# A change to a kernel

A Trainium2 kernel in Tile for eight cores. Each change is traced through the code before it is run; then its result is given, and at the end why.

## The reference

~~~python
import math
import jax, jax.numpy as jnp
from jax import lax
import numpy as np
D_MODEL = 2048
BATCH = 1
SEQ = 256
DEPTH = 2
N_MIXERS = 2
POOL_WINDOWS = (2, 4, 8, 16)
N_POOL_GROUPS = len(POOL_WINDOWS)
POOL_GROUP = D_MODEL // N_POOL_GROUPS
RET_HEADS = 8
RET_QK_DIM = D_MODEL
RET_V_DIM = 2 * D_MODEL
RET_HEAD_QK = RET_QK_DIM // RET_HEADS
RET_HEAD_V = RET_V_DIM // RET_HEADS
RET_CHUNK = 128
ROPE_BASE = 10000.0
D_FF = 4 * D_MODEL
N_POOL_LAYERS = (DEPTH + 1) // 2
N_RET_LAYERS = DEPTH // 2
EPS = 1e-6
ADA_SCALE = 0.5
kernel_name = 'hybrid_pool_retention_adaln_trunk'
def rmsnorm(x, g):
    xf = x.astype(jnp.float32)
    y = xf * lax.rsqrt(jnp.mean(xf * xf, axis=-1, keepdims=True) + EPS)
    return (y * g.astype(jnp.float32)).astype(x.dtype)
def modulate(h, shift, scale):
    return h * (1 + scale[:, None, :]) + shift[:, None, :]
def pool_mixer(h, w_grp, ls):
    B, S, D = h.shape
    hf = h.astype(jnp.float32)
    cs = jnp.concatenate([jnp.zeros((B, 1, D), jnp.float32), jnp.cumsum(hf, axis=1)], axis=1)
    t = jnp.arange(S)
    outs = []
    for gi, w in enumerate(POOL_WINDOWS):
        lo_c, hi_c = gi * POOL_GROUP, (gi + 1) * POOL_GROUP
        cs_g = cs[:, :, lo_c:hi_c]
        lo = jnp.maximum(t + 1 - w, 0)
        cnt = (t + 1 - lo).astype(jnp.float32)
        mean = (cs_g[:, 1:] - cs_g[:, lo]) / cnt[None, :, None]
        outs.append(mean - hf[:, :, lo_c:hi_c])
    p = jnp.stack(outs, axis=2).astype(h.dtype)
    y = jnp.einsum('bsgc,gcd->bsgd', p, w_grp).reshape(B, S, D)
    return y * ls
def rotary(x, pos):
    d = x.shape[-1]
    inv = ROPE_BASE ** (-jnp.arange(0, d, 2, dtype=jnp.float32) / d)
    ang = pos.astype(jnp.float32)[:, None] * inv[None, :]
    cos = jnp.cos(ang)[None, :, None, :]
    sin = jnp.sin(ang)[None, :, None, :]
    x1, x2 = x[..., 0::2], x[..., 1::2]
    return jnp.stack([x1 * cos - x2 * sin, x1 * sin + x2 * cos], axis=-1).reshape(x.shape)
def retention(h, w_in, w_out):
    B, S, _ = h.shape
    H, dk, dv, C = RET_HEADS, RET_HEAD_QK, RET_HEAD_V, RET_CHUNK
    n = S // C
    proj = h @ w_in
    q, k, v, g = jnp.split(proj, [RET_QK_DIM, 2 * RET_QK_DIM, 2 * RET_QK_DIM + RET_V_DIM], axis=-1)
    pos = jnp.arange(S)
    q = rotary(q.reshape(B, S, H, dk).astype(jnp.float32), pos)
    k = rotary(k.reshape(B, S, H, dk).astype(jnp.float32), pos) * (dk ** -0.5)
    v = v.reshape(B, S, H, dv).astype(jnp.float32)
    gamma = 1.0 - 2.0 ** (-5.0 - jnp.arange(H, dtype=jnp.float32))
    log_g = jnp.log(gamma)
    j = jnp.arange(C, dtype=jnp.float32)
    diff = j[:, None] - j[None, :]
    intra = jnp.where(diff[None] >= 0, jnp.exp(jnp.maximum(diff, 0.0)[None] * log_g[:, None, None]), 0.0)
    q_dec = jnp.exp((j[None, :] + 1.0) * log_g[:, None])[None, :, :, None]
    k_dec = jnp.exp((C - 1.0 - j[None, :]) * log_g[:, None])[None, :, :, None]
    chunk_dec = jnp.exp(C * log_g)[None, :, None, None]
    def to_chunks(a):
        return a.reshape(B, n, C, H, a.shape[-1]).transpose(1, 0, 3, 2, 4)
    def step(state, inp):
        qc, kc, vc = inp
        scores = jnp.einsum('bhid,bhjd->bhij', qc, kc) * intra[None]
        inner = jnp.einsum('bhij,bhje->bhie', scores, vc)
        cross = jnp.einsum('bhid,bhde->bhie', qc * q_dec, state)
        new_state = chunk_dec * state + jnp.einsum('bhjd,bhje->bhde', kc * k_dec, vc)
        return new_state, inner + cross
    state0 = jnp.zeros((B, H, dk, dv), jnp.float32)
    _, y = lax.scan(step, state0, (to_chunks(q), to_chunks(k), to_chunks(v)))
    y = y.transpose(1, 0, 3, 2, 4).reshape(B, S, H, dv)
    mu = jnp.mean(y, axis=-1, keepdims=True)
    var = jnp.mean((y - mu) ** 2, axis=-1, keepdims=True)
    y = ((y - mu) * lax.rsqrt(var + EPS)).reshape(B, S, RET_V_DIM).astype(h.dtype)
    return (jax.nn.silu(g) * y) @ w_out
def sq_relu_mlp(h, w1, w2):
    a = jax.nn.relu(h @ w1)
    return (a * a) @ w2
def setup_float32(seed: int = 0) -> dict:
    key = jax.random.key(0)
    ks = jax.random.split(key, 13)
    D = D_MODEL
    nrm = jax.random.normal
    x = nrm(ks[0], (BATCH, SEQ, D), jnp.float32)
    c = nrm(ks[1], (BATCH, D), jnp.float32)
    ada_w = nrm(ks[2], (DEPTH, 2, D, 3 * D), jnp.float32) * (ADA_SCALE * D ** -0.5)
    ada_b = nrm(ks[3], (DEPTH, 2, 3 * D), jnp.float32) * 0.02
    norm_g = 1.0 + 0.05 * nrm(ks[4], (DEPTH, 2, D), jnp.float32)
    pool_w = nrm(ks[5], (N_POOL_LAYERS, N_POOL_GROUPS, POOL_GROUP, POOL_GROUP), jnp.float32) * POOL_GROUP ** -0.5
    pool_scale = 1.0 + 0.1 * nrm(ks[6], (N_POOL_LAYERS, D), jnp.float32)
    ret_w_in = nrm(ks[7], (N_RET_LAYERS, D, 2 * RET_QK_DIM + 2 * RET_V_DIM), jnp.float32) * D ** -0.5
    ret_w_out = nrm(ks[8], (N_RET_LAYERS, RET_V_DIM, D), jnp.float32) * RET_V_DIM ** -0.5
    mlp_w1 = nrm(ks[9], (DEPTH, D, D_FF), jnp.float32) * D ** -0.5
    mlp_w2 = nrm(ks[10], (DEPTH, D_FF, D), jnp.float32) * D_FF ** -0.5
    final_g = 1.0 + 0.05 * nrm(ks[11], (D,), jnp.float32)
    return {'x': x, 'c': c, 'ada_w': ada_w, 'ada_b': ada_b, 'norm_g': norm_g,
            'pool_w': pool_w, 'pool_scale': pool_scale, 'ret_w_in': ret_w_in, 'ret_w_out': ret_w_out,
            'mlp_w1': mlp_w1, 'mlp_w2': mlp_w2, 'final_g': final_g}
def reference_float32(x, c, ada_w, ada_b, norm_g, pool_w, pool_scale, ret_w_in, ret_w_out, mlp_w1, mlp_w2, final_g):
    cond = jax.nn.silu(c)
    for i in range(DEPTH):
        mod = jnp.einsum('bd,sdk->bsk', cond, ada_w[i]) + ada_b[i]
        shift_t, scale_t, gate_t = jnp.split(mod[:, 0], 3, axis=-1)
        shift_m, scale_m, gate_m = jnp.split(mod[:, 1], 3, axis=-1)
        h = modulate(rmsnorm(x, norm_g[i, 0]), shift_t, scale_t)
        if i % N_MIXERS == 0:
            y = pool_mixer(h, pool_w[i // N_MIXERS], pool_scale[i // N_MIXERS])
        else:
            y = retention(h, ret_w_in[i // N_MIXERS], ret_w_out[i // N_MIXERS])
        x = x + gate_t[:, None, :] * y
        h = modulate(rmsnorm(x, norm_g[i, 1]), shift_m, scale_m)
        x = x + gate_m[:, None, :] * sq_relu_mlp(h, mlp_w1[i], mlp_w2[i])
    return rmsnorm(x, final_g)
_drawn_inputs = setup_float32
def setup_float32(seed=0):
    import zlib
    import numpy as np
    out = dict(_drawn_inputs(seed))
    spreads = {}
    factors = {}
    for name, (base, spread) in spreads.items():
        noise = np.random.default_rng([zlib.crc32(name.encode()), seed]).standard_normal(out[name].shape)
        drawn = base * np.exp(spread * noise) if base else spread * noise
        out[name] = __import__('jax').numpy.asarray(drawn.astype(out[name].dtype))
    for name, factor in factors.items():
        out[name] = (out[name] * factor).astype(out[name].dtype)
    return out
def setup_inputs():
    return {k: jnp.asarray(v).astype(jnp.bfloat16) for k, v in setup_float32(0).items()}
def reference(**inputs):
    out = reference_float32(**{k: v.astype(jnp.float32) for k, v in inputs.items()})
    return jax.tree.map(lambda v: v.astype(jnp.bfloat16), out)
~~~

## The kernel

This version passes the check below.

~~~python
import numpy as np
import ml_dtypes
import concourse.bass as bass
import concourse.tile as tile
from concourse import mybir
BF = mybir.dt.bfloat16
F32 = mybir.dt.float32
ACT = mybir.ActivationFunctionType
ALU = mybir.AluOpType
ALL = [list(range(8))]
EPS = 1e-6
NSEND = 18
PIECES = 4
def input_shard_spec():
    cores = ("core_a", "core_b", "hbm")
    return {
        "pool_w": (None, ("core_a", "core_b"), None, "hbm"),
        "x": (None, None, ("core_a", "core_b")),
        "mlp_w1": (None, None, cores),
        "mlp_w2": (None, cores, None),
        "ret_w_out": (None, cores, None),
    }
def pool_tables():
    out = np.zeros((4, 256, 256), np.float32)
    for g, w in enumerate((2, 4, 8, 16)):
        for t in range(256):
            lo = max(t + 1 - w, 0)
            out[g, lo : t + 1, t] = 1.0 / (t + 1 - lo)
        out[g] -= np.eye(256, dtype=np.float32)
    return out.reshape(4 * 256, 256).astype(ml_dtypes.bfloat16)
def rope_tables():
    d = 256
    inv = 10000.0 ** (-np.arange(0, d, 2, dtype=np.float32) / d)
    ang = np.arange(256, dtype=np.float32)[None, :] * inv[:, None].astype(np.float32)
    return np.stack([np.cos(ang), np.sin(ang)], axis=1).astype(np.float32)
def decay_tables():
    gamma = 1.0 - 2.0 ** (-5.0 - np.arange(8, dtype=np.float64))
    lg = np.log(gamma)
    i = np.arange(128)
    diff = (i[None, :] - i[:, None]).astype(np.float64)
    near = np.where(diff[None] >= 0, np.exp(np.maximum(diff, 0)[None] * lg[:, None, None]), 0.0)
    far = np.exp((diff + 128.0)[None] * lg[:, None, None])
    return (np.stack([near, far], axis=2) / 16.0).astype(np.float32).reshape(8 * 128, 256)
def kernel(tc: tile.TileContext, ins: dict, outs: list) -> None:
    nc = tc.nc
    V, S, PE, SP = nc.vector, nc.scalar, nc.tensor, nc.sync
    out = outs[0]
    x_in, c_in, ada_w, ada_b = ins["x"], ins["c"], ins["ada_w"], ins["ada_b"]
    w_in = ins["ret_w_in"]
    t_pool = nc.inline_tensor(pool_tables(), name="t_pool")
    t_rope = nc.inline_tensor(rope_tables(), name="t_rope")
    t_decay = nc.inline_tensor(decay_tables(), name="t_decay")
    t_eye = nc.inline_tensor(np.eye(128, dtype=np.float32), name="t_eye")
    pid_v = nc.vector.partition_id()
    with (
        tc.sbuf_pool(name="wp", bufs=15) as wp,
        tc.sbuf_pool(name="one", bufs=1) as one,
        tc.sbuf_pool(name="two", bufs=2) as two,
        tc.psum_pool(name="pm", bufs=4) as pm,
        tc.psum_pool(name="pa", bufs=2) as pa,
        tc.psum_pool(name="psm", bufs=2) as psm,
    ):
        PAY = 264
        ss0_all = one.tile([128, 8, 2], F32, name="ss0_all")
        a_all = one.tile([128, 8, 2], F32, name="a_all")
        every = [one.tile([128, 8, PAY], BF, name=f"every{c}") for c in range(2)]
        rcv = [one.tile([128, 8, PAY], BF, name=f"rcv{c}") for c in range(2)]
        buffers = [ss0_all[:], a_all[:], every[0][:], every[1][:], rcv[0][:], rcv[1][:]]
        with (
            tc.collective(replica_groups=ALL, shared_outs=buffers, sems=NSEND + 2) as cc,
            tc.manual_schedule(engines={mybir.EngineType.PE, mybir.EngineType.SP, mybir.EngineType.DVE, mybir.EngineType.Activation}),
        ):
            sends, order = [], []
            def settle(upto):
                while sends and len(sends) > upto:
                    slot, src = sends.pop(0)
                    cc.wait_inc(
                        slot,
                        nc.gpsimd.remote_dma_broadcast_local_sem_inc,
                        acquire_for_writing=[src],
                        block_collective=True,
                    )
            slots = iter(cc.sems[2:])
            def send(dst, src, **pattern):
                settle(1)
                there, here = next(slots), cc.sems[len(order) % 2]
                order.append(here)
                inc = cc.remote_dma_broadcast_einops(dst, src, remote_sem=there, local_sem=here, **pattern)
                cc.wait_inc(there, inc, acquire=[dst])
                sends.append((here, src))
            def gather(dst, src):
                send(dst, src, repeat="R p f -> S p R f")
            def scatter(dst, src):
                send(dst, src, rearrange="R p S f -> S p R f")
            bulk = []
            depth = 4
            def bulk_dma(dst, src):
                d = SP.dma_start(out=dst, in_=src)
                if len(bulk) >= depth:
                    tc.add_manual_dep(
                        d.ins,
                        bulk[-depth].ins.name,
                        mybir.DependencyInfo(mybir.DependencyClass.Sync, mybir.DependencyReason.DATA),
                        reason="short DMA queues",
                    )
                bulk.append(d)
            def load(dst, src, k):
                step = max(k // PIECES, 1)
                for q in range(0, k, step):
                    bulk_dma(dst[:, q : q + step, :], src(slice(q, q + step)))
                    if small:
                        d, f = small.pop(0)
                        SP.dma_start(out=d, in_=f)
            ct = one.tile([128, 16], BF, name="ct")
            S.dma_start(out=ct[:], in_=c_in[0].rearrange("(p k) -> p k", k=16))
            xg = one.tile([128, 2, 512], BF, name="xg", tag="sg0")
            S.dma_start(out=xg[:], in_=x_in[0].rearrange("(a p) d -> p a d", p=128))
            eye = one.tile([128, 128], F32, name="eye")
            S.dma_start(out=eye[:], in_=t_eye[:])
            pw = one.tile([128, 4, 256], BF, name="pw", tag="rope")
            SP.dma_start(out=pw[:], in_=ins["pool_w"][0, 0].rearrange("(k p) d -> p k d", p=128))
            pid = SP.partition_id()
            mine = bass.ds(pid * 256, 256)
            rows = one.tile([16, 256], BF, name="rows")
            rows2 = one.tile([2, 256], BF, name="rows2")
            pmat = one.tile([128, 2, 256], BF, name="pmat", tag="vT1")
            xo = one.tile([128, 2, 256], BF, name="xo")
            small = [
                (rows[0:12, :], ada_b[:].rearrange("i s (a d) -> (i s a) d", a=3)[:, mine]),
                (rows[12:16, :], ins["norm_g"][:].rearrange("i s d -> (i s) d")[:, mine]),
                (pmat[:], t_pool[bass.ds((pid // 2) * 256, 256), :].rearrange("(a p) t -> p a t", p=128)),
                (rows2[0:1, :], ins["pool_scale"][:, mine]),
                (rows2[1:2, :], ins["final_g"][:].rearrange("(o d) -> o d", o=1)[:, mine]),
                (xo[:], x_in[0].rearrange("(a p) d -> p a d", p=128)[:, :, bass.ds((pid % 2) * 256, 256)]),
            ]
            table = S.preload_act_table_set("natural_log_exp_and_others")
            def load_ada(i, s, part):
                w = wp.tile([128, 16, 256], BF, name="w")
                src = ada_w[i, s].rearrange("(p k) n -> p k n", k=16)
                load(w, lambda q: src[:, q, bass.ds(pid * 256 + part * 2048, 256)], 16)
                ada[i, s, part] = w
            def load_cols(src, first, width=256):
                k = src.shape[0] // 128
                w = wp.tile([128, k, width], BF, name="w")
                load(w, lambda q: src.rearrange("(k p) n -> p k n", p=128)[:, q, bass.ds(first, width)], k)
                return w
            SHIFT, SCALE, GATE = 0, 1, 2
            ada = {}
            load_ada(0, 0, SCALE)
            load_ada(0, 0, GATE)
            load_ada(0, 1, SCALE)
            W1, W2 = {}, {}
            load_ada(0, 1, SHIFT)
            W1[0] = [load_cols(ins["mlp_w1"][0], m * 256) for m in range(4)]
            W2[0] = [load_cols(ins["mlp_w2"][0], m * 512, 512) for m in range(4)]
            load_ada(0, 1, GATE)
            load_ada(1, 0, SCALE)
            wq = load_cols(w_in[0], pid * 256)
            load_ada(1, 0, SHIFT)
            wk = load_cols(w_in[0], pid * 256 + 2048)
            rope = one.tile([128, 2, 256], F32, name="rope", tag="rope")
            SP.dma_start(out=rope[:], in_=t_rope[:])
            decay = one.tile([128, 2, 128], F32, name="decay")
            SP.dma_start(out=decay[:], in_=t_decay[bass.ds(pid * 128, 128), :].rearrange("p (a t) -> p a t", a=2))
            wv = [load_cols(w_in[0], pid * 512 + (4096 + 256 * m)) for m in range(2)]
            depth = 3
            wg = [load_cols(w_in[0], pid * 512 + (8192 + 256 * m)) for m in range(2)]
            load_ada(1, 0, GATE)
            load_ada(1, 1, SCALE)
            wo = [load_cols(ins["ret_w_out"][0], m * 1024, 1024) for m in range(2)]
            load_ada(1, 1, SHIFT)
            W1[1] = [load_cols(ins["mlp_w1"][1], m * 256) for m in range(4)]
            W2[1] = [load_cols(ins["mlp_w2"][1], m * 512, 512) for m in range(4)]
            load_ada(1, 1, GATE)
            eyeb = one.tile([128, 128], BF, name="eyeb")
            V.tensor_copy(eyeb[:], eye[:])
            onesf = one.tile([128, 128], F32, name="onesf")
            V.memset(onesf[:], 1.0)
            ones1 = one.tile([128, 1], BF, name="ones1")
            V.memset(ones1[:], 1.0)
            meanb = one.tile([128, 128], BF, name="meanb")
            V.memset(meanb[:], 1.0 / 512.0)
            epsc = one.tile([128, 1], F32, name="epsc")
            V.memset(epsc[:], EPS)
            cond = one.tile([128, 16], BF, name="cond")
            ce = one.tile([128, 16], F32, name="ce")
            first = S.activation(ce[:], ct[:], ACT.Exp, scale=-1.0)
            tc.add_manual_dep(
                first.ins,
                table.ins.name,
                mybir.DependencyInfo(mybir.DependencyClass.NoSync, mybir.DependencyReason.DATA),
                reason="one table set holds every function used",
            )
            V.tensor_scalar(ce[:], ce[:], 1.0, None, op0=ALU.add)
            V.reciprocal(ce[:], ce[:])
            V.tensor_tensor(cond[:], ce[:], ct[:], op=ALU.mult)
            ss0 = one.tile([128, 2], F32, name="ss0")
            for a in range(2):
                junk = two.tile([128, 512], F32, name="junk", bufs=2, tag="rot")
                S.activation(junk[:], xg[:, a, :], ACT.Square, accum_out=ss0[:, a : a + 1])
            gather(ss0_all[:], ss0[:])
            def rstd_of(dst, parts, axis, count=2048.0):
                V.reduce_sum(dst, parts, axis=axis)
                S.activation(dst, dst, ACT.Ln, scale=1.0 / count, bias=epsc[:])
                S.activation(dst, dst, ACT.Exp, scale=-0.5)
            rs0 = one.tile([128, 2], F32, name="rs0")
            rstd_of(rs0[:], ss0_all[:].rearrange("p r a -> p a r"), mybir.AxisListType.X, 4096.0)
            xn = one.tile([128, 2, 512], BF, name="xn", tag="sg1")
            for a in range(2):
                V.tensor_scalar(xn[:, a, :], xg[:, a, :], rs0[:, a : a + 1], None, op0=ALU.mult)
            cols = one.tile([128, 2, 18], F32, name="cols")
            def to_columns(src, first, n):
                for h in range(2):
                    pt = psm.tile([128, 18], BF, name="small")
                    PE.transpose(pt[:, 0:n], src[:, h * 128 : (h + 1) * 128], eyeb[0:n, 0:n])
                    V.tensor_copy(cols[:, h, first : first + n], pt[:, 0:n])
            def g_col(i, s):
                return cols[:, :, 12 + 2 * i + s]
            mods = {}
            def mod(i, s, part, rows_first=None):
                w = ada[i, s, part]
                ps = pa.tile([128, 2], F32, name="at")
                for h in range(2):
                    for k in range(16):
                        PE.matmul(ps[:, h : h + 1], w[:, k, h * 128 : (h + 1) * 128], cond[:, k : k + 1], start=k == 0, stop=k == 15)
                if rows_first:
                    to_columns(*rows_first)
                m = one.tile([128, 2], F32, name=f"mod{i}{s}{part}")
                V.tensor_tensor(m[:], ps[:], cols[:, :, (2 * i + s) * 3 + part], op=ALU.add)
                if part == SCALE:
                    V.scalar_tensor_tensor(m[:], m[:], 1.0, g_col(i, s), op0=ALU.add, op1=ALU.mult)
                mods[i, s, part] = m
            mod(0, 0, SCALE, (rows, 0, 16))
            gather(a_all[:], mods[0, 0, SCALE][:])
            a_grp = one.tile([128, 2, 2], F32, name="a_grp")
            V.tensor_copy(a_grp[:], a_all[:, bass.ds((pid_v // 2) * 2, 2), :])
            pT = one.tile([128, 4, 256], BF, name="pT", tag="vT0")
            for k in range(4):
                pp = pm.tile([128, 256], F32, name="mm")
                for a in range(2):
                    PE.matmul(pp[:], xn[:, a, k * 128 : (k + 1) * 128], pmat[:, a, :], start=a == 0, stop=a == 1)
                sc = a_grp[:, k // 2, k % 2 : k % 2 + 1]
                if k % 2:
                    S.activation(pT[:, k, :], pp[:], ACT.Copy, scale=sc)
                else:
                    V.tensor_scalar(pT[:, k, :], pp[:], sc, None, op0=ALU.mult)
            mod(0, 0, GATE, (rows2, 16, 2))
            gl = one.tile([128, 2], F32, name="gl")
            V.tensor_tensor(gl[:], mods[0, 0, GATE][:], cols[:, :, 16], op=ALU.mult)
            xT = one.tile([128, 2, 256], F32, name="xT")
            for h in range(2):
                px = psm.tile([128, 256], BF, name="small")
                for a in range(2):
                    PE.transpose(px[:, a * 128 : (a + 1) * 128], xo[:, a, h * 128 : (h + 1) * 128], eyeb[:])
                if h:
                    S.activation(xT[:, h, :], px[:], ACT.Copy)
                else:
                    V.tensor_copy(xT[:, h, :], px[:])
            for h in range(2):
                py = pm.tile([128, 256], F32, name="mm")
                for k in range(4):
                    PE.matmul(py[:], pw[:, k, h * 128 : (h + 1) * 128], pT[:, k, :], start=k == 0, stop=k == 3)
                V.scalar_tensor_tensor(xT[:, h, :], py[:], gl[:, h : h + 1], xT[:, h, :], op0=ALU.mult, op1=ALU.add)
            xcur = {c: xT[:, :, c * 128 : (c + 1) * 128] for c in range(2)}
            def bcast2(ap, n):
                return ap.rearrange("p (o f) -> p o f", o=1).broadcast_to([128, n, 128])
            def hi_lo(dst, ps):
                V.tensor_copy(dst[:, 0:1], ps)
                V.tensor_tensor(dst[:, 1:2], ps, dst[:, 0:1], op=ALU.subtract)
            squares, pays = {}, {}
            def square(c):
                squares[c] = two.tile([128, 2, 128], BF, name="sq")
                S.activation(squares[c][:], xcur[c], ACT.Square)
            def sum_sq(c):
                ps = psm.tile([128, 1], F32, name="small")
                for h in range(2):
                    PE.matmul(ps[:], squares[c][:, h, :], ones1[:], start=h == 0, stop=h == 1)
                return ps
            def fill_x(c, i, s, shift):
                square(c)
                pay = pays[c] = two.tile([128, PAY], BF, name="pay")
                for h in range(2):
                    V.tensor_scalar(pay[:, h * 130 : h * 130 + 128], xcur[c][:, h, :], mods[i, s, SCALE][:, h : h + 1], None, op0=ALU.mult)
                nc.gpsimd.memset(pay[:, 128:130], 0.0)
                nc.gpsimd.memset(pay[:, 258:264], 0.0)
                if shift:
                    V.tensor_copy(pay[:, 128:259:130], mods[i, s, SHIFT][:])
            def send_x(c):
                ps = sum_sq(c)
                hi_lo(pays[c][:, 260:262], ps[:])
                gather(every[c][:], pays[c][:])
            rb = {}
            diag = {}
            def sum_squares(c):
                ssum = two.tile([128, 1], F32, name="ssum")
                V.reduce_sum(ssum[:], every[c][:, :, 260:262], axis=mybir.AxisListType.XY)
                diag[c] = two.tile([128, 128], F32, name="diag")
                V.tensor_scalar(diag[c][:], eye[:], ssum[:], None, op0=ALU.mult)
            def find_rb(c):
                if c not in diag:
                    sum_squares(c)
                pb = psm.tile([128, 128], F32, name="small")
                PE.matmul(pb[:], onesf[:], diag.pop(c)[:], start=True, stop=True)
                rb[c] = two.tile([128, 128], F32, name="rb")
                S.activation(rb[c][:], pb[:], ACT.Ln, scale=1.0 / 2048.0, bias=epsc[:])
                S.activation(rb[c][:], rb[c][:], ACT.Exp, scale=-0.5)
            def moving(c, k, bias):
                o = (k % 2) * 130
                return every[c][:, k // 2, o : o + (129 if bias else 128)]
            open_ps = {}
            def project(c, w, cols_of, biases=None, first=0, new=False, part=None):
                bias = biases is not None
                ps = open_ps.pop(c) if part == 1 else pm.tile([128, 2, 256], F32, name="mm")
                n = 129 if bias else 128
                for b in range(2) if part is None else (part,):
                    for k in range(16):
                        PE.matmul(ps[:, b, 0:n], w[:, k, cols_of(b)], moving(c, k, bias), start=k == 0, stop=k == 15)
                    if new and b == 0:
                        find_rb(c)
                if part == 0:
                    open_ps[c] = ps
                    return
                if bias:
                    V.tensor_copy(biases[:, first : first + 2], ps[:, :, 128])
                t = two.tile([128, 2, 128], F32, name="t", bufs=5)
                V.tensor_tensor(t[:], ps[:, :, 0:128], bcast2(rb[c][:], 2), op=ALU.mult)
                return t
            blk = lambda b: slice(b * 128, (b + 1) * 128)
            snd = {}
            def take_shift():
                V.tensor_copy(every[0][:, :, 128:259:130], every[1][:, :, 128:259:130])
            def out_group(c, g, w_tiles, per_tile, kk, rhs, between=None):
                if g == 0:
                    snd[c] = two.tile([128, 8, 256], BF, name="snd")
                for half in range(2):
                    if half and between:
                        between()
                    ps = pm.tile([128, 2, 128], F32, name="mm")
                    for d in range(2):
                        j = g * 4 + half * 2 + d
                        w = w_tiles[j // per_tile]
                        for k in range(kk):
                            PE.matmul(ps[:, d, :], w[:, k, blk(j % per_tile)], rhs(k), start=k == 0, stop=k == kk - 1)
                    flat = ps[:].rearrange("p a b -> p (a b)")
                    if half:
                        V.tensor_copy(snd[c][:, 2 * g + 1, :], flat)
                    else:
                        S.activation(snd[c][:, 2 * g, :], flat, ACT.Copy)
                if g == 3:
                    scatter(rcv[c][:, :, 0:256], snd[c][:])
            def add_parts(c, gate):
                pr = psm.tile([128, 2, 128], F32, name="small")
                for r in range(8):
                    PE.matmul(pr[:].rearrange("p a b -> p (a b)"), eyeb[:], rcv[c][:, r, 0:256], start=r == 0, stop=r == 7)
                xnew = two.tile([128, 2, 128], F32, name="xnew", bufs=4)
                for h in range(2):
                    V.scalar_tensor_tensor(xnew[:, h, :], pr[:, h, :], gate[:, h : h + 1], xcur[c][:, h, :], op0=ALU.mult, op1=ALU.add)
                xcur[c] = xnew[:]
            def activate(c, t, hT, bias, m):
                r = two.tile([128, 2, 128], F32, name="r")
                for b in range(2):
                    S.activation(r[:, b, :], t[:, b, :], ACT.Relu, bias=bias[:, 2 * m + b : 2 * m + b + 1])
                V.tensor_tensor(hT[c][:, 2 * m : 2 * m + 2, :], r[:], r[:], op=ALU.mult)
            mod(0, 1, SCALE)
            for c in range(2):
                fill_x(c, 0, 1, False)
            send_x(0)
            bias = one.tile([128, 8], F32, name="bias0")
            hT = {c: two.tile([128, 8, 128], BF, name="hT") for c in range(2)}
            mod(0, 1, SHIFT)
            V.tensor_copy(pays[1][:, 128:259:130], mods[0, 1, SHIFT][:])
            send_x(1)
            warm = pa.tile([128, 128], F32, name="at")
            for _ in range(30):
                PE.matmul(warm[:], eyeb[:], eyeb[:], start=True, stop=True)
            for m in range(4):
                t0 = project(0, W1[0][m], blk, None if m < 2 else bias, 2 * m, m == 0)
                t1 = project(1, W1[0][m], blk, bias if m < 2 else None, 2 * m, m == 0)
                if m == 0:
                    take_shift()
                activate(0, t0, hT, bias, m)
                activate(1, t1, hT, bias, m)
            def w2_group(i, c, g, between=None):
                out_group(c, g, W2[i], 4, 8, lambda k: hT[c][:, k, :], between)
            for g in range(4):
                w2_group(0, 0, g)
            w2_group(0, 1, 0)
            mod(0, 1, GATE)
            add_parts(0, mods[0, 1, GATE])
            def scale_next():
                mod(1, 0, SCALE)
                fill_x(0, 1, 0, False)
            w2_group(0, 1, 1, scale_next)
            w2_group(0, 1, 2, lambda: send_x(0))
            w2_group(0, 1, 3)
            bq = one.tile([128, 12], F32, name="bq")
            nbg = one.tile([128, 4], F32, name="nbg")
            qk, vn, sg, sT, vT = {}, {}, {}, {}, {}
            even_odd = lambda b: slice(b, 256, 2)
            def rotate(c, n, t):
                cs = rope[:, :, c * 128 : (c + 1) * 128]
                for b in range(2):
                    S.activation(t[:, b, :], t[:, b, :], ACT.Identity, bias=bq[:, 2 * n + b : 2 * n + b + 1])
                p = two.tile([128, 2, 2, 128], F32, name="rot", bufs=2, tag="rot")
                for f in range(2):
                    V.tensor_tensor(p[:, f], t[:], bcast2(cs[:, f, :], 2), op=ALU.mult)
                o = one.tile([128, 2, 128], BF, name=f"qk{c}{n}")
                nc.gpsimd.tensor_tensor(o[:, 0, :], p[:, 0, 0, :], p[:, 1, 1, :], op=ALU.subtract)
                nc.gpsimd.tensor_tensor(o[:, 1, :], p[:, 1, 0, :], p[:, 0, 1, :], op=ALU.add)
                qk[c, n] = o
            def values_of(c, m, t):
                if c not in vT:
                    vT[c] = one.tile([128, 4, 128], BF, name=f"vT{c}", tag=f"vT{c}")
                for b in range(2):
                    S.activation(vT[c][:, 2 * m + b, :], t[:, b, :], ACT.Identity, bias=bq[:, 4 + 2 * m + b : 5 + 2 * m + b])
            tq = project(0, wq, even_odd, new=True)
            mod(1, 0, SHIFT)
            add_parts(1, mods[0, 1, GATE])
            fill_x(1, 1, 0, True)
            project(0, wk, even_odd, part=0)
            send_x(1)
            tk = project(0, wk, even_odd, part=1)
            tv = project(0, wv[0], blk)
            t = project(1, wq, even_odd, bq, 0, True)
            take_shift()
            rotate(0, 0, tq)
            rotate(1, 0, t)
            t = project(1, wk, even_odd, bq, 2)
            rotate(0, 1, tk)
            rotate(1, 1, t)
            t = project(1, wv[0], blk, bq, 4)
            values_of(0, 0, tv)
            values_of(1, 0, t)
            def flip_v(c):
                pv = psm.tile([128, 4, 128], BF, name="small")
                for m in range(4):
                    PE.transpose(pv[:, m, :], vT[c][:, m, :], eyeb[:])
                vn[c] = one.tile([128, 4, 128], BF, name=f"vn{c}")
                V.tensor_copy(vn[c][:], pv[:])
            def silu(c, m, t, halves=(0, 1)):
                if m == 0:
                    sg[c] = one.tile([128, 4, 128], F32, name=f"sg{c}", tag=f"sg{c}")
                n = len(halves)
                e = two.tile([128, 2, 128], F32, name="e", tag="e")
                for i, b in enumerate(halves):
                    S.activation(e[:, i, :], t[:, i, :], ACT.Exp, scale=-1.0, bias=nbg[:, 2 * m + b : 2 * m + b + 1])
                S.activation(e[:, 0:n, :], e[:, 0:n, :], ACT.Ln, bias=1.0)
                S.activation(e[:, 0:n, :], e[:, 0:n, :], ACT.Exp, scale=-1.0)
                for i, b in enumerate(halves):
                    V.scalar_tensor_tensor(sg[c][:, 2 * m + b, :], t[:, i, :], bq[:, 8 + 2 * m + b : 9 + 2 * m + b], e[:, i, :], op0=ALU.add, op1=ALU.mult)
            def project_half(c, w, b):
                ps = pm.tile([128, 2, 256], F32, name="mm")
                for k in range(16):
                    PE.matmul(ps[:, 0, 0:128], w[:, k, blk(b)], moving(c, k, False), start=k == 0, stop=k == 15)
                t = two.tile([128, 2, 128], F32, name="t", bufs=5)
                V.tensor_tensor(t[:, 0, :], ps[:, 0, 0:128], rb[c][:], op=ALU.mult)
                return t
            yv = {}
            def scores(c):
                for j in range(c + 1):
                    sp = pa.tile([128, 128], F32, name="at")
                    for b in range(2):
                        PE.matmul(sp[:], qk[j, 1][:, b, :], qk[c, 0][:, b, :], start=b == 0, stop=b == 1)
                    sT[c, j] = two.tile([128, 128], BF, name=f"sT{c}{j}", bufs=1)
                    V.tensor_tensor(sT[c, j][:], sp[:], decay[:, c - j, :], op=ALU.mult)
            def values(c):
                py = pa.tile([128, 4, 128], F32, name="at")
                for m in range(4):
                    for j in range(c + 1):
                        PE.matmul(py[:, m, :], vn[j][:, m, :], sT[c, j][:], start=j == 0, stop=j == c)
                yb = two.tile([128, 4, 128], BF, name="yb")
                S.activation(yb[:], py[:], ACT.Copy)
                yv[c] = py, yb
            def center(c):
                py, yb = yv[c]
                pmu = psm.tile([128, 128], F32, name="small")
                for m in range(4):
                    PE.matmul(pmu[:], meanb[:], yb[:, m, :], start=m == 0, stop=m == 3)
                mu = two.tile([128, 128], F32, name="mu")
                V.tensor_copy(mu[:], pmu[:])
                yc = two.tile([128, 4, 128], F32, name="yc")
                V.tensor_tensor(yc[:], py[:], bcast2(mu[:], 4), op=ALU.subtract)
                ysq = two.tile([128, 4, 128], BF, name="ysq")
                S.activation(ysq[:], yc[:], ACT.Square)
                yv[c] = yc, ysq
            zT = {}
            def spread(c):
                yc, ysq = yv[c]
                pva = psm.tile([128, 128], F32, name="small")
                for m in range(4):
                    PE.matmul(pva[:], meanb[:], ysq[:, m, :], start=m == 0, stop=m == 3)
                rv = two.tile([128, 128], F32, name="rv")
                S.activation(rv[:], pva[:], ACT.Ln, bias=epsc[:])
                S.activation(rv[:], rv[:], ACT.Exp, scale=-0.5)
                V.tensor_tensor(yc[:], yc[:], bcast2(rv[:], 4), op=ALU.mult)
            def gated(c, ms=slice(0, 4)):
                if c not in zT:
                    zT[c] = two.tile([128, 4, 128], BF, name="zT")
                V.tensor_tensor(zT[c][:, ms, :], yv[c][0][:, ms, :], sg[c][:, ms, :], op=ALU.mult)
            def wo_group(c, g, between=None):
                out_group(c, g, wo, 8, 4, lambda k: zT[c][:, k, :], between)
            t = project(0, wv[1], blk, bq, 6)
            values_of(0, 1, t)
            scores(0)
            t = project(1, wv[1], blk)
            values_of(1, 1, t)
            scores(1)
            flip_v(0)
            project(0, wg[0], blk, bq, 8, part=0)
            flip_v(1)
            t = project(0, wg[0], blk, bq, 8, part=1)
            V.tensor_scalar(nbg[:, 0:2], bq[:, 8:10], -1.0, None, op0=ALU.mult)
            values(0)
            values(1)
            silu(0, 0, t)
            project(0, wg[1], blk, bq, 10, part=0)
            center(0)
            center(1)
            t = project(0, wg[1], blk, bq, 10, part=1)
            V.tensor_scalar(nbg[:, 2:4], bq[:, 10:12], -1.0, None, op0=ALU.mult)
            project(1, wg[0], blk, part=0)
            spread(0)
            silu(0, 1, t)
            gated(0)
            t = project(1, wg[0], blk, part=1)
            spread(1)
            mod(1, 0, GATE)
            mod(1, 1, SCALE)
            silu(1, 0, t)
            gated(1, slice(0, 2))
            for g in range(4):
                wo_group(0, g)
            for b in range(2):
                t = project_half(1, wg[1], b)
                silu(1, 1, t, (b,))
                gated(1, slice(2 + b, 3 + b))
            mod(1, 1, SHIFT)
            add_parts(0, mods[1, 0, GATE])
            fill_x(0, 1, 1, True)
            wo_group(1, 0, lambda: send_x(0))
            for g in range(1, 4):
                wo_group(1, g)
            bias1 = one.tile([128, 8], F32, name="bias1")
            hT = {c: two.tile([128, 8, 128], BF, name="hT") for c in range(2)}
            for m in range(4):
                if m == 3:
                    sum_squares(1)
                for part in (0, 1) if m == 2 else (None,):
                    if part == 1:
                        send_x(1)
                    t = project(0, W1[1][m], blk, bias1, 2 * m, m == 0, part)
                activate(0, t, hT, bias1, m)
                if m == 1:
                    add_parts(1, mods[1, 0, GATE])
                    fill_x(1, 1, 1, False)
            for m in range(4):
                t = project(1, W1[1][m], blk, new=m == 0)
                activate(1, t, hT, bias1, m)
            def last_group(first, n, g, parts, between=None):
                c, o = first // 128, first % 128
                if g == 0:
                    snd[first] = two.tile([128, 8, 2, n], BF, name="snd", tag="snd")
                for half in range(2):
                    if half and between:
                        between()
                    ps = pm.tile([128, 2, n], F32, name="mm")
                    for d in range(2):
                        j = g * 4 + half * 2 + d
                        for k in range(8):
                            PE.matmul(ps[:, d, :], W2[1][j // 4][:, k, blk(j % 4)], hT[c][:, k, o : o + n], start=k == 0, stop=k == 7)
                    if half:
                        V.tensor_copy(snd[first][:, 2 * g + 1], ps[:])
                    else:
                        S.activation(snd[first][:, 2 * g], ps[:], ACT.Copy)
                if g == 3:
                    scatter(parts, snd[first][:].rearrange("p s a b -> p s (a b)"))
            def last_add(first, n, parts):
                c, o = first // 128, first % 128
                pr = psm.tile([128, 2, n], F32, name="small")
                for r in range(8):
                    PE.matmul(pr[:].rearrange("p a b -> p (a b)"), eyeb[:], parts[:, r, :], start=r == 0, stop=r == 7)
                xnew = two.tile([128, 2, n], F32, name="xnew", bufs=4)
                sq = two.tile([128, 2, n], BF, name="sq")
                xs = two.tile([128, 2, n], BF, name="xs")
                for h in range(2):
                    V.scalar_tensor_tensor(xnew[:, h, :], pr[:, h, :], mods[1, 1, GATE][:, h : h + 1], xcur[c][:, h, o : o + n], op0=ALU.mult, op1=ALU.add)
                    S.activation(sq[:, h, :], xnew[:, h, :], ACT.Square)
                for h in range(2):
                    V.tensor_scalar(xs[:, h, :], xnew[:, h, :], cols[:, h, 17:18], None, op0=ALU.mult)
                return sq, xs
            def last_send(n, sums, dst):
                sq, xs = sums
                pay = two.tile([n, 258], BF, name="payf")
                ps = psm.tile([n, 1], F32, name="small")
                for h in range(2):
                    PE.matmul(ps[:], sq[:, h, :], ones1[:], start=h == 0, stop=h == 1)
                pt = psm.tile([n, 256], BF, name="small")
                for h in range(2):
                    PE.transpose(pt[:, h * 128 : (h + 1) * 128], xs[:, h, :], eyeb[:])
                hi_lo(pay[:, 256:258], ps[:])
                S.activation(pay[:, 0:256], pt[:], ACT.Copy)
                gather(dst, pay[:])
            def last_store(first, n, ev):
                rs = two.tile([n, 1], F32, name="rs")
                V.reduce_sum(rs[:], ev[:, :, 256:258], axis=mybir.AxisListType.XY)
                S.activation(rs[:], rs[:], ACT.Ln, scale=1.0 / 2048.0, bias=epsc[0:n, :])
                S.activation(rs[:], rs[:], ACT.Exp, scale=-0.5)
                ob = two.tile([n, 8, 256], BF, name="ob", tag="snd")
                for q in range(2):
                    part = slice(4 * q, 4 * q + 4)
                    V.tensor_scalar(ob[:, part, :], ev[:, part, 0:256], rs[:], None, op0=ALU.mult)
                    SP.dma_start(
                        out=out[0, first : first + n, q * 1024 : (q + 1) * 1024],
                        in_=ob[:, part, :].rearrange("p r d -> p (r d)"),
                    )
            A, B, C = (0, 128), (128, 64), (192, 64)
            parts = {A: rcv[0][:, :, 0:256], B: rcv[1][:, :, 0:128], C: rcv[1][:, :, 128:256]}
            ends = {A: every[0][:, :, 0:258], B: every[1][0:64, :, 0:258], C: rcv[0][0:64, :, 0:258]}
            for g in range(4):
                last_group(*A, g, parts[A])
            mod(1, 1, GATE)
            for g in range(4):
                last_group(*B, g, parts[B])
            sums = last_add(*A, parts[A])
            last_group(*C, 0, parts[C])
            last_send(128, sums, ends[A])
            last_group(*C, 1, parts[C])
            last_group(*C, 2, parts[C])
            sums = last_add(*B, parts[B])
            last_group(*C, 3, parts[C])
            last_send(64, sums, ends[B])
            last_store(*A, ends[A])
            sums = last_add(*C, parts[C])
            last_send(64, sums, ends[C])
            last_store(*B, ends[B])
            last_store(*C, ends[C])
            settle(0)
~~~

## The check

Each version is built for the chip and then run in the instruction-level simulator with its race detector on. The run must end, and the outputs must be finite and agree with the reference within bounds. A version can fail by a data race, a semaphore race, a deadlock, NaN or inf, wrong values, a read of memory that it has not written, or a refusal by the build. The simulator fills memory that was never written with NaN and refuses most reads of bytes that still belong to an earlier tile. Tile gives a tile its slot at its first write; tiles of one tag take their slots in the order in which the code first writes them, while other ready work may be reordered; a deadlock over slots is found when the kernel is built.

## Change 1, to the kernel above

~~~diff
--- before.py
+++ after.py
@@ -63,9 +63,11 @@
         PAY = 264
         ss0_all = one.tile([128, 8, 2], F32, name="ss0_all")
         a_all = one.tile([128, 8, 2], F32, name="a_all")
-        every = [one.tile([128, 8, PAY], BF, name=f"every{c}") for c in range(2)]
+        every32 = [one.tile([128, 8, PAY // 2], F32, name=f"every{c}") for c in range(2)]
+        every = [e[:].bitcast(BF) for e in every32]
+        end32 = one.tile([128, 8, 65], F32, name="end32")
         rcv = [one.tile([128, 8, PAY], BF, name=f"rcv{c}") for c in range(2)]
-        buffers = [ss0_all[:], a_all[:], every[0][:], every[1][:], rcv[0][:], rcv[1][:]]
+        buffers = [ss0_all[:], a_all[:], every32[0][:], every32[1][:], rcv[0][:], rcv[1][:], end32[:]]
         with (
             tc.collective(replica_groups=ALL, shared_outs=buffers, sems=NSEND + 2) as cc,
             tc.manual_schedule(engines={mybir.EngineType.PE, mybir.EngineType.SP, mybir.EngineType.DVE, mybir.EngineType.Activation}),
@@ -165,9 +167,9 @@
             wv = [load_cols(w_in[0], pid * 512 + (4096 + 256 * m)) for m in range(2)]
             depth = 3
             wg = [load_cols(w_in[0], pid * 512 + (8192 + 256 * m)) for m in range(2)]
+            wo = [load_cols(ins["ret_w_out"][0], m * 1024, 1024) for m in range(2)]
             load_ada(1, 0, GATE)
             load_ada(1, 1, SCALE)
-            wo = [load_cols(ins["ret_w_out"][0], m * 1024, 1024) for m in range(2)]
             load_ada(1, 1, SHIFT)
             W1[1] = [load_cols(ins["mlp_w1"][1], m * 256) for m in range(4)]
             W2[1] = [load_cols(ins["mlp_w2"][1], m * 512, 512) for m in range(4)]
@@ -264,10 +266,7 @@
             xcur = {c: xT[:, :, c * 128 : (c + 1) * 128] for c in range(2)}
             def bcast2(ap, n):
                 return ap.rearrange("p (o f) -> p o f", o=1).broadcast_to([128, n, 128])
-            def hi_lo(dst, ps):
-                V.tensor_copy(dst[:, 0:1], ps)
-                V.tensor_tensor(dst[:, 1:2], ps, dst[:, 0:1], op=ALU.subtract)
-            squares, pays = {}, {}
+            squares, pays, pay32 = {}, {}, {}
             def square(c):
                 squares[c] = two.tile([128, 2, 128], BF, name="sq")
                 S.activation(squares[c][:], xcur[c], ACT.Square)
@@ -278,7 +277,8 @@
                 return ps
             def fill_x(c, i, s, shift):
                 square(c)
-                pay = pays[c] = two.tile([128, PAY], BF, name="pay")
+                pay32[c] = two.tile([128, PAY // 2], F32, name="pay")
+                pay = pays[c] = pay32[c][:].bitcast(BF)
                 for h in range(2):
                     V.tensor_scalar(pay[:, h * 130 : h * 130 + 128], xcur[c][:, h, :], mods[i, s, SCALE][:, h : h + 1], None, op0=ALU.mult)
                 nc.gpsimd.memset(pay[:, 128:130], 0.0)
@@ -287,13 +287,13 @@
                     V.tensor_copy(pay[:, 128:259:130], mods[i, s, SHIFT][:])
             def send_x(c):
                 ps = sum_sq(c)
-                hi_lo(pays[c][:, 260:262], ps[:])
-                gather(every[c][:], pays[c][:])
+                V.tensor_copy(pay32[c][:, 130:131], ps[:])
+                gather(every32[c][:], pay32[c][:])
             rb = {}
             diag = {}
             def sum_squares(c):
                 ssum = two.tile([128, 1], F32, name="ssum")
-                V.reduce_sum(ssum[:], every[c][:, :, 260:262], axis=mybir.AxisListType.XY)
+                V.reduce_sum(ssum[:], every32[c][:, :, 130:131], axis=mybir.AxisListType.XY)
                 diag[c] = two.tile([128, 128], F32, name="diag")
                 V.tensor_scalar(diag[c][:], eye[:], ssum[:], None, op0=ALU.mult)
             def find_rb(c):
@@ -375,10 +375,13 @@
                 PE.matmul(warm[:], eyeb[:], eyeb[:], start=True, stop=True)
             for m in range(4):
                 t0 = project(0, W1[0][m], blk, None if m < 2 else bias, 2 * m, m == 0)
+                if m >= 2:
+                    activate(0, t0, hT, bias, m)
                 t1 = project(1, W1[0][m], blk, bias if m < 2 else None, 2 * m, m == 0)
                 if m == 0:
                     take_shift()
-                activate(0, t0, hT, bias, m)
+                if m < 2:
+                    activate(0, t0, hT, bias, m)
                 activate(1, t1, hT, bias, m)
             def w2_group(i, c, g, between=None):
                 out_group(c, g, W2[i], 4, 8, lambda k: hT[c][:, k, :], between)
@@ -437,6 +440,7 @@
                     PE.transpose(pv[:, m, :], vT[c][:, m, :], eyeb[:])
                 vn[c] = one.tile([128, 4, 128], BF, name=f"vn{c}")
                 V.tensor_copy(vn[c][:], pv[:])
+            gates = {}
             def silu(c, m, t, halves=(0, 1)):
                 if m == 0:
                     sg[c] = one.tile([128, 4, 128], F32, name=f"sg{c}", tag=f"sg{c}")
@@ -446,6 +450,9 @@
                     S.activation(e[:, i, :], t[:, i, :], ACT.Exp, scale=-1.0, bias=nbg[:, 2 * m + b : 2 * m + b + 1])
                 S.activation(e[:, 0:n, :], e[:, 0:n, :], ACT.Ln, bias=1.0)
                 S.activation(e[:, 0:n, :], e[:, 0:n, :], ACT.Exp, scale=-1.0)
+                gates[c, m] = t, e, halves
+            def silu_mul(c, m):
+                t, e, halves = gates[c, m]
                 for i, b in enumerate(halves):
                     V.scalar_tensor_tensor(sg[c][:, 2 * m + b, :], t[:, i, :], bq[:, 8 + 2 * m + b : 9 + 2 * m + b], e[:, i, :], op0=ALU.add, op1=ALU.mult)
             def project_half(c, w, b):
@@ -516,26 +523,31 @@
             project(0, wg[1], blk, bq, 10, part=0)
             center(0)
             center(1)
+            silu_mul(0, 0)
             t = project(0, wg[1], blk, bq, 10, part=1)
             V.tensor_scalar(nbg[:, 2:4], bq[:, 10:12], -1.0, None, op0=ALU.mult)
+            spread(0)
+            gated(0, slice(0, 2))
+            silu(0, 1, t)
+            silu_mul(0, 1)
+            gated(0, slice(2, 4))
             project(1, wg[0], blk, part=0)
-            spread(0)
-            silu(0, 1, t)
-            gated(0)
+            spread(1)
             t = project(1, wg[0], blk, part=1)
-            spread(1)
-            mod(1, 0, GATE)
-            mod(1, 1, SCALE)
             silu(1, 0, t)
+            silu_mul(1, 0)
             gated(1, slice(0, 2))
             for g in range(4):
                 wo_group(0, g)
             for b in range(2):
                 t = project_half(1, wg[1], b)
                 silu(1, 1, t, (b,))
+                silu_mul(1, 1)
                 gated(1, slice(2 + b, 3 + b))
+            mod(1, 0, GATE)
+            mod(1, 1, SCALE)
+            add_parts(0, mods[1, 0, GATE])
             mod(1, 1, SHIFT)
-            add_parts(0, mods[1, 0, GATE])
             fill_x(0, 1, 1, True)
             wo_group(1, 0, lambda: send_x(0))
             for g in range(1, 4):
@@ -580,42 +592,58 @@
                 for r in range(8):
                     PE.matmul(pr[:].rearrange("p a b -> p (a b)"), eyeb[:], parts[:, r, :], start=r == 0, stop=r == 7)
                 xnew = two.tile([128, 2, n], F32, name="xnew", bufs=4)
-                sq = two.tile([128, 2, n], BF, name="sq")
+                sq = two.tile([128, 2, 128], BF, name="sq")
                 xs = two.tile([128, 2, n], BF, name="xs")
                 for h in range(2):
                     V.scalar_tensor_tensor(xnew[:, h, :], pr[:, h, :], mods[1, 1, GATE][:, h : h + 1], xcur[c][:, h, o : o + n], op0=ALU.mult, op1=ALU.add)
-                    S.activation(sq[:, h, :], xnew[:, h, :], ACT.Square)
+                    copies = [128, 128 // n, n]
+                    S.activation(
+                        sq[:, h, :].rearrange("p (o f) -> p o f", f=n),
+                        xnew[:, h, :].rearrange("p (o f) -> p o f", o=1).broadcast_to(copies),
+                        ACT.Square,
+                    )
                 for h in range(2):
                     V.tensor_scalar(xs[:, h, :], xnew[:, h, :], cols[:, h, 17:18], None, op0=ALU.mult)
                 return sq, xs
             def last_send(n, sums, dst):
                 sq, xs = sums
-                pay = two.tile([n, 258], BF, name="payf")
-                ps = psm.tile([n, 1], F32, name="small")
+                f = 256 * n // 128
+                pay32 = two.tile([128, f // 2 + 1], F32, name="payf")
+                pay = pay32[:].bitcast(BF)
+                ps = psm.tile([128, 1], F32, name="small")
                 for h in range(2):
                     PE.matmul(ps[:], sq[:, h, :], ones1[:], start=h == 0, stop=h == 1)
-                pt = psm.tile([n, 256], BF, name="small")
-                for h in range(2):
-                    PE.transpose(pt[:, h * 128 : (h + 1) * 128], xs[:, h, :], eyeb[:])
-                hi_lo(pay[:, 256:258], ps[:])
-                S.activation(pay[:, 0:256], pt[:], ACT.Copy)
-                gather(dst, pay[:])
+                pt = psm.tile([128, f], BF, name="small")
+                flat = xs[:].rearrange("p h t -> p (h t)")
+                for q in range(f // 128):
+                    PE.transpose(pt[:, q * 128 : (q + 1) * 128], flat[:, q * 128 : (q + 1) * 128], eyeb[:])
+                V.tensor_copy(pay32[:, f // 2 :], ps[:])
+                S.activation(pay[:, 0:f], pt[:], ACT.Copy)
+                gather(dst, pay32[:])
             def last_store(first, n, ev):
-                rs = two.tile([n, 1], F32, name="rs")
-                V.reduce_sum(rs[:], ev[:, :, 256:258], axis=mybir.AxisListType.XY)
-                S.activation(rs[:], rs[:], ACT.Ln, scale=1.0 / 2048.0, bias=epsc[0:n, :])
+                f = 256 * n // 128
+                rs = two.tile([128, 1], F32, name="rs")
+                V.reduce_sum(rs[:], ev[:, :, f // 2 :], axis=mybir.AxisListType.XY)
+                S.activation(rs[:], rs[:], ACT.Ln, scale=1.0 / 2048.0, bias=epsc[:])
                 S.activation(rs[:], rs[:], ACT.Exp, scale=-0.5)
-                ob = two.tile([n, 8, 256], BF, name="ob", tag="snd")
+                ob = wp.tile([128, 8, f], BF, name="w")
                 for q in range(2):
                     part = slice(4 * q, 4 * q + 4)
-                    V.tensor_scalar(ob[:, part, :], ev[:, part, 0:256], rs[:], None, op0=ALU.mult)
-                    SP.dma_start(
-                        out=out[0, first : first + n, q * 1024 : (q + 1) * 1024],
-                        in_=ob[:, part, :].rearrange("p r d -> p (r d)"),
-                    )
+                    V.tensor_scalar(ob[:, part, :], ev.bitcast(BF)[:, part, 0:f], rs[:], None, op0=ALU.mult)
+                    if n == 128:
+                        SP.dma_start(
+                            out=out[0, first : first + n, q * 1024 : (q + 1) * 1024],
+                            in_=ob[:, part, :].rearrange("p r d -> p (r d)"),
+                        )
+                if n == 64:
+                    for h in range(2):
+                        SP.dma_start(
+                            out=out[0, first : first + n, :].rearrange("t (r h d) -> t r h d", r=8, h=2)[:, :, h, :],
+                            in_=ob[h * 64 : (h + 1) * 64],
+                        )
             A, B, C = (0, 128), (128, 64), (192, 64)
             parts = {A: rcv[0][:, :, 0:256], B: rcv[1][:, :, 0:128], C: rcv[1][:, :, 128:256]}
-            ends = {A: every[0][:, :, 0:258], B: every[1][0:64, :, 0:258], C: rcv[0][0:64, :, 0:258]}
+            ends = {A: every32[0][:, :, 0:129], B: every32[1][:, :, 0:65], C: end32[:]}
             for g in range(4):
                 last_group(*A, g, parts[A])
             mod(1, 1, GATE)
~~~

### Trace

1. The hunks, in order.
   - Buffers: `every32` F32 [128,8,132] with bf16 views; new `end32` F32 [128,8,65] in pool `one` and the shared list.
   - `wo` loads move ahead of two ada loads (tag `w`, 15 slots).
   - `hi_lo` goes; `pay32` F32 [128,132] (tag `pay`); the sum of squares goes through column 130 as one fp32.
   - First MLP: `activate(0, ...)` moves before chunk 1's projection for m>=2.
   - `silu` splits into `silu` and `silu_mul`; `spread`, `gated`, two `mod` calls and `add_parts(0, ...)` move.
   - Tail: `sq` is widened to 128 columns with copies; `payf`, `pt`, `rs` use 128 partitions; `ob` moves to tag `w`; chunks B and C store in two halves; `ends` are F32.

2. Is every byte of the payload written before the fp32 send? `fill_x` writes bf16 0:128, 130:258, then memsets 128:130 and 258:264. That is all 264 elements. fp32 column 130 is bf16 260:262, inside the memset; `V.tensor_copy(pay32[c][:, 130:131], ps[:])` follows in code on the same tile, so Tile orders the two writes. The shift write at 128 and 258 misses 260. The receiver reads `every32[c][:, :, 130:131]`, eight fp32 values, reduced over XY to [128,1]. Closed; fp32 is at least as accurate as the removed hi/lo pair.

3. Are the views legal? Row 132 fp32 becomes 264 bf16, so `moving` offsets 0 and 130 are unchanged. `every32[0][:, :, 0:129]` bitcasts to [128,8,258], innermost step 1. DMA source and destination are both F32, so no cast arises. Starts are 4-byte aligned for fp32, 2-byte for bf16. Nothing here breaks the element alignment rule that the Trainium skill gives on its SBUF page.

4. Can the load order deadlock? Number the `w` tiles: 0-3 ada, 4-7 W1[0], 8-11 W2[0], 12 ada01G, 13 ada10 scale, 14 wq, 15 ada10 shift, 16 wk, 17-18 wv, 19-20 wg, 21-22 wo, 23 ada10 gate, 24 ada11 scale, 25 ada11 shift, 26-29 W1[1], 30-33 W2[1], 34 ada11 gate, 35-37 `ob`. Tile n needs about tile n-15 finished. First moved: 21 needs 6, W1[0], done in the first MLP. 23 and 24 need 8, W2[0], and 12, whose readers precede both `mod` calls. Middle: 30 needs 15, `mod(1, 0, SHIFT)`. Last load: 34 needs 19, read last by `project(1, wg[0], ..., part=1)`, which needs only tiles up to 20. `ob` 35 needs 20, read in `project_half`; 36 and 37 need 23 and 24, read in the moved `mod` calls. No reader waits on a load behind its own slot's successor. The moved mods read 23 and 24 later, but still before `ob` is first written. Closed.

5. Does the early `activate` read unwritten bias? For m=2,3, `project(0, ..., bias, 2*m)` copies bias columns 4:6 and 6:8 before returning; activation reads those columns. For m=0,1 chunk 1 writes them and activation still follows it. Every[0]'s shift column is set by `take_shift()` at m=0. Closed.

6. Does `silu_mul` find its operands? `silu(0,0)` stores t, e; before `silu_mul(0,0)` come only part 0 of a projection and the two centers, with no new `t` or `e`. `nbg[:, 2:4]` is written before `silu(0,1)`. `gated(0, slice(0,2))` follows `spread(0)` and `silu_mul(0,0)`; slice(2,4) follows `silu_mul(0,1)`. In the loop, `gates[1,1]` is overwritten for b=0 then b=1 and consumed each trip; sg columns 2 and 3 are gated in turn. `sg[1]` is made at m=0. Closed.

7. PSUM: could the moved calls hold banks in a cycle? `at` has two banks, both held by `py` until the `yc` subtraction of each center; both `mod` calls come later still. `spread(0)` takes one `small` bank and frees it by the ACT Ln. `mm` holds one open projection at a time there. `add_parts(0)` follows GATE, and `fill_x(0,1,1,True)` follows SCALE and SHIFT. Closed.

8. Cross-core: can a gather land in every[0] while it is read? A peer sends after its `add_parts(0)`, which needs this core's `scatter` from `wo_group(0,3)`; PE reads of every[0] for wg[1] stand earlier and feed that group through sg and zT. For every[1], `project_half` precedes `wo_group(1, ...)`, which feeds the next send. `end32` has one write round and one reader. The send count stays 1+1+2+2+2+2+2+3+3 = 18 = NSEND. Closed.

9. Tail with n=128: f=256, `sq` copies [128,1,128], two transposes, `pay32` 129 columns, as `ends[A]`. With n=64: `copies` is [128,2,64], so sq column h'*64+t repeats token t; the matmul gives [128,1] with both halves correct. `flat` is [128,128], column h*64+t; one transpose gives partition h*64+t, columns the 128 channels of half h. `pay32` has 65 columns, all written: bf16 0:128 and fp32 64. `ends[B]` and `end32` are 65 wide. The sum is read at `f // 2`: 128 or 64.

10. Stores for n=64: `ob[h*64:(h+1)*64]` is [64,8,128]; the output view `t (r h d)` at h is [64,8,128] with channel r*256+h*128+d. That matches the sender's layout. Both q trips write all eight r before the stores. `ob` is 4096 or 2048 bytes in an 8192-byte slot. The ACT broadcast is a zero step on an input's free dimension, an ordinary access-pattern step.

11. `payf` has two slots and three users. At C's write, sends ran scatterA, scatterB, gatherA, scatterC, gatherB; `settle(1)` in gatherB popped gatherA. Closed.

12. Space, padded to 32 bytes. `wp`: 15 x 8192 = 122880. `one`: shared buffers 64+64+8448+2080+8448 = 19104; the rest (sg0, sg1, rope, vT0, xT at 2048 each, vT1, xo, decay at 1024, rows and rows2 and eye and onesf at 512, eyeb and meanb 256, qk 2048, vn 2048, twelve mods 384, cols 160, fourteen small ones 512) comes to 20992; total 40096. `two`: rot 4096, sq 1024, pay 1088, ssum 64, diag 1024, rb 1024, t 5120, snd 8192, xnew 4096, hT 4096, r 2048, e 2048, sT 768, yb 2048, mu 1024, yc 4096, ysq 2048, rv 1024, zT 2048, xs 1024, payf 1088, rs 64 = 49152. Sum 212128. The Trainium skill's SBUF page leaves about 208 KiB after the descriptor scratch: 864 bytes spare. Tight, yet it fits.

13. Weighing: no fault follows from the printed lines. The riskiest new access is the 64-token tail, closed by `copies = [128, 128 // n, n]` together with the `t (r h d)` store view; the second risk is the small space margin. The forecast is a pass.

Verdict before the run: it passes the check (chance of passing: 86 in 100).

### Result

The version passed the check.

## Why change 1 passed

A near version produced NaN or inf:

~~~text
concourse.bass_interp.WorkerFailure: Worker process crashed during simulation: 1 (exit code 1), 2 (exit code 1), 3 (exit code 1), 6 (exit code 1), 7 (exit code 1), 8 (exit code 1)
Worker 1 raised bass_rust.NonfiniteError: pay_521 has 1 nan elements, 0.002959280303030303%
(The other workers' errors are in this exception's `raised`, and on stderr.)
~~~

From that version to this one (the hunks that bear on the fault; 2 others are left out):

~~~diff
--- before.py
+++ after.py
@@ -64,7 +64,9 @@
         ss0_all = one.tile([128, 8, 2], F32, name="ss0_all")
         a_all = one.tile([128, 8, 2], F32, name="a_all")
-        every = [one.tile([128, 8, PAY], BF, name=f"every{c}") for c in range(2)]
+        every32 = [one.tile([128, 8, PAY // 2], F32, name=f"every{c}") for c in range(2)]
+        every = [e[:].bitcast(BF) for e in every32]
+        end32 = one.tile([128, 8, 65], F32, name="end32")
         rcv = [one.tile([128, 8, PAY], BF, name=f"rcv{c}") for c in range(2)]
-        buffers = [ss0_all[:], a_all[:], every[0][:], every[1][:], rcv[0][:], rcv[1][:]]
+        buffers = [ss0_all[:], a_all[:], every32[0][:], every32[1][:], rcv[0][:], rcv[1][:], end32[:]]
         with (
             tc.collective(replica_groups=ALL, shared_outs=buffers, sems=NSEND + 2) as cc,
@@ -276,5 +278,6 @@
             def fill_x(c, i, s, shift):
                 square(c)
-                pay = pays[c] = two.tile([128, PAY], BF, name="pay")
+                pay32[c] = two.tile([128, PAY // 2], F32, name="pay")
+                pay = pays[c] = pay32[c][:].bitcast(BF)
                 for h in range(2):
                     V.tensor_scalar(pay[:, h * 130 : h * 130 + 128], xcur[c][:, h, :], mods[i, s, SCALE][:, h : h + 1], None, op0=ALU.mult)
@@ -285,11 +288,11 @@
             def send_x(c):
                 ps = sum_sq(c)
-                V.tensor_copy(pays[c][:, 260:262].bitcast(F32), ps[:])
-                gather(every[c][:], pays[c][:])
+                V.tensor_copy(pay32[c][:, 130:131], ps[:])
+                gather(every32[c][:], pay32[c][:])
             rb = {}
             diag = {}
             def sum_squares(c):
                 ssum = two.tile([128, 1], F32, name="ssum")
-                V.reduce_sum(ssum[:], every[c][:, :, 260:262].bitcast(F32), axis=mybir.AxisListType.XY)
+                V.reduce_sum(ssum[:], every32[c][:, :, 130:131], axis=mybir.AxisListType.XY)
                 diag[c] = two.tile([128, 128], F32, name="diag")
                 V.tensor_scalar(diag[c][:], eye[:], ssum[:], None, op0=ALU.mult)
@@ -606,5 +609,6 @@
                 sq, xs = sums
                 f = 256 * n // 128
-                pay = two.tile([128, f + 2], BF, name="payf")
+                pay32 = two.tile([128, f // 2 + 1], F32, name="payf")
+                pay = pay32[:].bitcast(BF)
                 ps = psm.tile([128, 1], F32, name="small")
                 for h in range(2):
@@ -614,11 +618,11 @@
                 for q in range(f // 128):
                     PE.transpose(pt[:, q * 128 : (q + 1) * 128], flat[:, q * 128 : (q + 1) * 128], eyeb[:])
-                V.tensor_copy(pay[:, f : f + 2].bitcast(F32), ps[:])
+                V.tensor_copy(pay32[:, f // 2 :], ps[:])
                 S.activation(pay[:, 0:f], pt[:], ACT.Copy)
-                gather(dst, pay[:])
+                gather(dst, pay32[:])
             def last_store(first, n, ev):
                 f = 256 * n // 128
                 rs = two.tile([128, 1], F32, name="rs")
-                V.reduce_sum(rs[:], ev[:, :, f : f + 2].bitcast(F32), axis=mybir.AxisListType.XY)
+                V.reduce_sum(rs[:], ev[:, :, f // 2 :], axis=mybir.AxisListType.XY)
                 S.activation(rs[:], rs[:], ACT.Ln, scale=1.0 / 2048.0, bias=epsc[:])
                 S.activation(rs[:], rs[:], ACT.Exp, scale=-0.5)
@@ -640,5 +644,5 @@
             A, B, C = (0, 128), (128, 64), (192, 64)
             parts = {A: rcv[0][:, :, 0:256], B: rcv[1][:, :, 0:128], C: rcv[1][:, :, 128:256]}
-            ends = {A: every[0][:, :, 0:258], B: every[1][:, :, 0:130], C: rcv[0][:, :, 0:130]}
+            ends = {A: every32[0][:, :, 0:129], B: every32[1][:, :, 0:65], C: end32[:]}
             for g in range(4):
                 last_group(*A, g, parts[A])
~~~

The fragile place is the fp32 sum of squares that rides in a bf16 payload. Its low 16 bits are arbitrary, so read as a bf16 element they can have an all-ones exponent, which is NaN unless the mantissa bits are all zero (then it is inf). The near version kept `pay` as a BF tile and wrote `pays[c][:, 260:262].bitcast(F32)`. Its message counts one NaN element, 0.002959280303030303%: one in 128 x 264 = 33792, the size of a bf16 `pay`. The element is likely 260, the low half; the message names the tile, not the index.

The count in the message shows that finiteness was judged in bf16, the dtype in which the near version both declared and sent `pay`; the two runs do not tell those apart, since the repair changes both to F32. Here `pay32[c] = two.tile([128, PAY // 2], F32, name="pay")` makes the sum one fp32 element. The bf16 pairs stay finite too, because an fp32 takes its exponent from its upper half, which is a finite bf16.

`every32`, `end32` and the tail's `pay32` are declared F32 likewise. No bf16 reader touches the sum: `moving` stops before element 259, `take_shift` uses 128 and 258, and the final scaling takes `0:f`. A NaN-patterned low half is harmless data, so the near failure is likely the checker's alone; not run on a chip. The kernel before the change sent two real bf16 numbers through `hi_lo`.

The trace in hindsight. The forecast held, but no step tested whether half of an fp32 is a finite bf16. Step 2 proved that every byte is written, and step 3 only that the views are legal; the F32 tiles stand in step 1, but that they decide the case went unnoticed.

Step 12 is false in places. "twelve mods 384": eleven exist, since shift (0, 0) is never loaded, so 352. "fourteen small ones 512": thirteen, 480. "comes to 20992": its own list adds to 21024, and the true figure is 20960. So `one` holds 40064, the total is 212096, and about 700 bytes are spare, not "864 bytes spare".

The pass settles the space doubt and the values of the 64-token tail in the simulator. Step 13 named that tail as riskiest, away from the dtype.

To carry over. When a change packs raw fp32 bits into a narrower float tile, check in which dtype the tile is tested for NaN. Declaring it F32 and viewing it as bf16 keeps both finite only while each upper-half bf16 is finite and no bf16 reader takes the fp32's low half.
